# A change to a kernel

A Trainium2 kernel in raw Bass. Each change is traced through the code before it is run; then its result is given, and at the end why.

## The inputs

From the reference program:

~~~python
D_MODEL = 1024
BATCH = 1
SEQ = 256
DEPTH = 2
FOX_HEADS = 4
FOX_HEAD_DIM = 64
MOBA_HEADS = 4
MOBA_HEAD_DIM = 64
MOBA_BLOCK = 256
MOBA_TOPK = 3
MOBA_Q_CHUNK = 32
MLA_HEADS = 8
MLA_NOPE_DIM = 64
MLA_ROPE_DIM = 32
MLA_V_DIM = 64
MLA_Q_RANK = 256
MLA_KV_RANK = 128
ROPE_THETA = 10000.0
T5_BUCKETS = 32
T5_MAX_DISTANCE = 128
Q_BLOCK = 128
D_FF = -(-8 * D_MODEL // (3 * 256)) * 256
RMS_EPS = 1e-6
FOX_W = FOX_HEADS * FOX_HEAD_DIM
MOBA_W = MOBA_HEADS * MOBA_HEAD_DIM
MLA_W = MLA_HEADS * MLA_V_DIM
MIX_WIDTH = FOX_W + MOBA_W + MLA_W
IN_SIZES = (FOX_W, FOX_W, FOX_W, FOX_HEADS, MOBA_W, MOBA_W, MOBA_W, MLA_Q_RANK, MLA_KV_RANK, MLA_ROPE_DIM)
IN_WIDTH = 3 * FOX_W + FOX_HEADS + 3 * MOBA_W + MLA_Q_RANK + MLA_KV_RANK + MLA_ROPE_DIM
DEPTH_2 = 4
CHUNK = 64
N_MIXERS = 3
NORM_EPS = 1e-6
N_SUBLAYER_NORMS = 6
HG_EXPAND = 128
HG_HEADS = D_MODEL // HG_EXPAND
HG_F_DIM = HG_HEADS * HG_EXPAND
HG_V_DIM = D_MODEL // HG_HEADS
HG_BLOCK = 16
HG_MID = HG_BLOCK // 2
def setup_inputs(seed=0):
    out = dict(first_inputs(seed))
    for name, value in second_inputs(seed + 1).items():
        if name != "x":
            out[name + "_2"] = value
    return out
def setup_inputs(seed=0):
    import zlib
    import numpy as np
    out = dict(_drawn_inputs(seed))
    spreads = {}
    factors = {}
    for name, (base, spread) in spreads.items():
        noise = np.random.default_rng([zlib.crc32(name.encode()), seed]).standard_normal(out[name].shape)
        drawn = base * np.exp(spread * noise) if base else spread * noise
        out[name] = __import__('jax').numpy.asarray(drawn.astype(out[name].dtype))
    for name, factor in factors.items():
        out[name] = (out[name] * factor).astype(out[name].dtype)
    return out
~~~

## The kernel

This version passes the check below. Parts that the changes do not touch are left out, as marked.

~~~python
from contextlib import ExitStack, contextmanager
import numpy as np
import concourse.bass as bass
from concourse import mybir
F32 = mybir.dt.float32
F32R = mybir.dt.float32r
U32 = mybir.dt.uint32
ALU = mybir.AluOpType
ACT = mybir.ActivationFunctionType
AXX = mybir.AxisListType.X
P = 128
S = 256
NT = S // P
D = 1024
KD = D // P
LAYERS = 2
FF = 2816
CH = 256
# ... lines 19 to 24 left out
HD = 64
# ... lines 26 to 35 left out
DIFF_LAYER, DIFF_H = 1, 8
# ... lines 37 to 42 left out
FFN_JOBS = ({"A1": GATE_JOBS[0:1], "E2": GATE_JOBS[1:2], "A2": GATE_JOBS[2:3], "E3": GATE_JOBS[3:4],
             "A3": [(0, 0)], "E4": [(0, 1), (0, 2)], "A4": [(0, 3)], "E5": [(0, 4)], "A5": [(0, 5)], "E6": [(0, 6), (0, 7)],
             "A6": [(1, 0)], "E7": [(1, 1)], "A7": [(1, 2)], "E8": [(1, 3)], "A8": [(1, 4)], "E9": [(1, 5)], "A9": [(1, 6)],
# ... lines 46 to 51 stand in the diff
SUM_ROWS = (64, 0, 96, 32)
GROUPS = {"fox": (0, 0, 256), "moba": (1, 256, 512), "mla": (2, 512, 1024)}
# ... lines 54 to 87 left out
class Steps:
# ... lines 89 to 93 left out
    def step(self, name, sem=None, by=1):
        sem = sem or self.own
        key = sem.name
        self.count[key] = self.count.get(key, 0) + by
        if name:
            self.table[name] = (sem, self.count[key], tuple(i for i, _, _ in self.loops))
        return by
# ... lines 101 to 104 left out
    def at(self, name, back=0):
        if name not in self.table:
            return 1
        sem, value, where = self.table[name]
        mine = {i: reg for i, reg, _ in self.loops}
        for i in where:
            if i not in mine:
                value += (self.trips[i] - 1) * self.per.get((i, sem.name), 0)
        if back:
            value -= back * self.per.get((self.loops[-1][0], sem.name), 0)
        for i in where:
            if i in mine:
                value = mine[i] * self.per.get((i, sem.name), 0) + value
        return value
    def units(self, value, which, ring=None):
# ... lines 120 to 126 left out
    def loop(self, name, turns, units):
        self.trips[name] = turns
        before, r, n = dict(self.count), self.r, self.n
# ... lines 130 to 139 left out
def program(nc, A, out, table, per, trips):
    ctx = ExitStack()
    with ctx:
# ... lines 143 to 151 left out
        h_hi = sb("h_hi", [P, KD, S], F32R)
        h_lo = sb("h_lo", [P, KD, S], F32R)
# ... lines 154 to 156 left out
        ones = sb("ones", [P, P])
        stat = sb("stat", [P, 4, 8])
# ... lines 159 to 163 left out
        at = [0]
        def m(shape):
            n = int(np.prod(shape))
            v = M[:, at[0]:at[0] + n]
            at[0] += n
            assert at[0] <= M.shape[1], at[0]
            names = "abcd"[:len(shape)]
            if len(shape) == 1:
                return v
            return v.rearrange(f"p ({' '.join(names)}) -> p {' '.join(names)}", **dict(zip(names[1:], shape[1:])))
        C_MIX, C_FFN, C_GROUP, C_QLAT, C_KVLAT, C_C = 0, 8, 16, 24, 26, 27
        C_MIXA, C_MIXB, C_FFNA, C_FFNB = 40, 48, 56, 64
        C_SUB = 72
        C_LB, C_GN, C_SUBLN, C_PSCALE, C_LBV, C_OML, C_SUBS = 168, 200, 202, 203, 212, 228, 244
        B = [ctx.enter_context(nc.psum_tensor(f"B{i}", [P, 512], F32)) for i in range(4)]
        Yt = ctx.enter_context(nc.psum_tensor("Y", [P, NT, D], F32))
        B += [Yt[:, i // 2, (i % 2) * 512:(i % 2) * 512 + 512] for i in range(4)]
        B = [b[:, :] for b in B]
# ... lines 182 to 184 left out
        vector_step, gpsimd_step = sem("vector_step"), sem("gpsimd_step")
# ... lines 186 to 190 left out
        unit_multiplied = sem("unit_multiplied")
# ... lines 192 to 200 left out
        def shape3(v, k):
            return v.rearrange("p (k n) -> p k n", k=k)
# ... lines 203 to 226 left out
        at[0] = 0
# ... lines 228 to 243 left out
        at[0] = 0
        dbias = m([DIFF_H, S])
        cdist = m([S])
        dq, dk = m([DIFF_H, S]), m([2 * DIFF_H, S])
        dv = m([NT, D])
# ... lines 249 to 252 left out
        o_hi = [a_hi[:, 0:2, :]] + [h_hi[:, 2 * u:2 * u + 2, :] for u in range(1, 4)]
# ... lines 254 to 265 stand in the diff
        def wrows(w, r0, k):
# ... lines 267 to 277 left out
        input_of = dict(zip(names, ["F1"] + names))
# ... lines 279 to 284 stand in the diff
        def jobs_of(p):
            return FFN_JOBS[int(p[1])] if p[0] == "F" else {}
        def job_number(p, place, i):
            before = sum(len(j) for j in FFN_JOBS[0].values()) if p == "F1" else 0
# ... lines 289 to 299 left out
        def _(sp):
# ... lines 301 to 317 left out
            def ffn(p, wgu, wdn):
                def jobs(place):
                    for n, (what, i) in enumerate(jobs_of(p).get(place, ()), job_number(p, place, 0) or 0):
# ... lines 321 to 325 left out
                        if what == "gate":
                            c = 2 * ADA_W + D
                            src = A["w_ada"][int(p[1])][2 * i * P:2 * i * P + 2 * P, c:c + D].rearrange("(k p) n -> p k n", p=P)
                            sp.dma_start(shape3(job_raw[slot], 2), src).then_inc(job_loaded[slot], 16)
# ... lines 330 to 404 left out
        def _(pe):
# ... lines 406 to 417 left out
            def stationary(o, name, ready=None, kt=KD):
                hi, lo = unit()
                for c in range(2):
                    for k in range(kt):
                        if ready and c == 0 and k % 4 == 0:
                            pe.wait_ge(vector_step, st.at(f"{ready}.h{NT - 1}.{k // 4}"))
                        s = slice(k * CH + c * P, k * CH + c * P + P)
# ... lines 425 to 433 stand in the diff
                            mm = mm3(o, lh[:, k, t * P:t * P + P], ll[:, k, t * P:t * P + P], hi[:, s], lo[:, s],
                                     k == 0, k == kt - 1)
                mm.then_inc(unit_multiplied, st.step(name, unit_multiplied))
            def into_y(name, lh, ll, first, last):
# ... lines 438 to 450 left out
            def into_y_pair(p, names, parts, first, last, before, between=0):
                units = []
                for t in range(NT):
                    for i, (lh, ll) in enumerate(parts):
                        if t == 0:
                            units.append(unit())
# ... lines 457 to 463 stand in the diff
                        mm.then_inc(tensor_step, st.step(f"{p}.y0"))
                if last:
                    st.alias(f"{p}.y1", names[1])
            def turned_input(p, t):
                pe.wait_ge(vector_step, st.at(f"{input_of[p]}.x{t}"))
                for k in range(KD):
# ... lines 470 to 475 stand in the diff
                    units.append(unit())
                    if i == 0:
                        work(*units[i], 0, p)
                    else:
                        work(*units[i], 0, None, lambda: turned_input(p, 1))
# ... lines 481 to 490 stand in the diff
                        pe.wait_ge(vector_step, st.at(f"{p}.xn{t}.{k // 4}"))
# ... lines 492 to 497 left out
            def whole_input(p):
                for t in range(NT):
                    transposes(p, xn, t)
            def first_pair(p, works, turned=False):
                units = []
                if not turned:
                    transposes(p, xn, 0)
                for i, (work, name) in enumerate(works):
                    units.append(unit())
                    work(*units[i], 0, p if i == 0 else None)
                    if i == 0 and not turned:
                        transposes(p, xn, 1)
                for i, (work, name) in enumerate(works):
                    work(*units[i], 1, p if i == 0 else None)\
                        .then_inc(unit_multiplied, st.step(name, unit_multiplied))
            def by_tokens(o, n):
                def work(hi, lo, t, ready, halfway=None):
                    for k in range(KD):
                        if halfway and k == KD // 2:
                            halfway()
                        if ready and k % 4 == 0:
                            pe.wait_ge(vector_step, st.at(f"{ready}.h{t}.{k // 4}"))
                        s = slice(k * n, k * n + n)
                        mm = mm3(o[:, t * n:t * n + n], h_hi[:, k, t * P:t * P + P], h_lo[:, k, t * P:t * P + P],
                                 hi[:, s], lo[:, s], k == 0, k == KD - 1)
                    return mm
                return work
# ... lines 525 to 539 left out
            def ffn(p, after=lambda c: None):
# ... lines 541 to 553 left out
                def last_inputs(t, i):
                    if t == 0:
                        pe.wait_ge(vector_step, st.at(f"{p}.{(names[-1], 'last')[i]}.act"))
# ... lines 557 to 583 left out
            def mixer1(l):
# ... lines 585 to 589 left out
                def at(e):
                    st.r = first + MIX_LOADS[l].index(e)
# ... lines 592 to 645 left out
                def turn(j):
                    pe.wait_ge(scalar_step, st.at(f"{p}.e{j}"))
                    if j:
                        pe.wait_ge(scalar_step, st.at(f"{p}.pT{j - 1}"))
                    for b in range(3):
                        mm = pe.transpose(B[2][:, b * P:b * P + P], ssb[:, j % 3, b * P:b * P + P], ident[:, :])
                    mm.then_inc(tensor_step, st.step(f"{p}.t{j}"))
# ... lines 653 to 759 left out
            def sum_columns(name, src, o):
                for k in range(src.shape[1] // P):
                    mm = pe.matmul(o[:, k:k + 1], src[:, k * P:k * P + P], ones[:, 0:1], start=True, stop=True)
                mm.then_inc(tensor_step, st.step(name))
            def hgrn(p):
                def stationary_unit(u, e, c):
# ... lines 766 to 775 stand in the diff
                    if c == 3:
# ... lines 777 to 781 left out
                    for h in range(2):
                        for t in range(NT):
                            ts = slice(t * P, t * P + P)
# ... lines 785 to 794 left out
                    for i in range(4):
# ... lines 796 to 800 left out
                        pe.matmul(B[bx][:, half], key_32[:, i, :], query_32[:, i, :], start=True, stop=True)
# ... lines 802 to 807 stand in the diff
                        hh = 2 * c + h
                        mm = pe.matmul(B[bs][:, 2 * P + h * P:2 * P + h * P + P], ksT[:, h, :],
# ... lines 810 to 824 left out
                def turn(g):
                    pe.wait_ge(vector_step, st.at(f"{p}.on{2 * g + 1}"))
                    if g == 0:
                        pe.wait_ge(vector_step, st.at(f"{p}.og2"))
                        pe.wait_ge(vector_step, st.at(f"{p}.S02"))
                        pe.wait_ge(vector_step, st.at(f"{p}.atm2"))
                    for t in range(NT):
                        b = hgrn_bank(t, g)
                        for k in range(4 * g, 4 * g + 4):
# ... lines 834 to 843 stand in the diff
                moving_unit(2, "v", 0)
                moving_unit(3, "g", 0)
                for c in range(1, 4):
# ... lines 847 to 860 stand in the diff
                def half(e, c):
                    b = B[{"q2": 1, "q3": 1, "q1": 1, "q0": 2, "k1": 2, "k2": 2, "k3": 2}.get(e, 0)]
                    if c == 0:
                        units[e] = unit()
                        before = {"k0": "v0", "q1": "v1", "k1": "q0", "v2": "k0", "q2": "q1", "k2": "k1", "v3": "v2",
                                  "q3": "q2", "k3": "k2"}.get(e)
                        if before:
                            pe.wait_ge(st.sem_of(f"{p}.{before}.ev"), st.at(f"{p}.{before}.ev"))
                    (moving_half if e[0] == "v" else stationary_half)(b, units[e], c, f"{p}.{e}" if c else None)
                def scores(j):
                    h, t = divmod(j, 2)
                    w = (t + 1) * P
# ... lines 873 to 879 stand in the diff
                    for g in range(2):
                        mm = pe.matmul(B[(4 if j < 12 else 0) + j % 2][:, g * S:g * S + w], dq[:, h, t * P:t * P + P],
                                       dk[:, 2 * h + g, 0:w], start=True, stop=True)
                    mm.then_inc(tensor_step, st.step(f"{p}.s{j}"))
                def turn(j):
                    t = j % 2
                    pe.wait_ge(vector_step, st.at(f"{p}.w{j}"))
                    if j >= 1:
                        pe.wait_ge(scalar_step, st.at(f"{p}.pT{j - 1}"))
                    for k in range(t + 1):
                        mm = pe.transpose(B[6 if j < 12 else 2][:, (t + k) * P:(t + k) * P + P], dw[:, t, k * P:k * P + P], ident[:, :])
                    mm.then_inc(tensor_step, st.step(f"{p}.t{j}"))
# ... lines 892 to 913 left out
                def out_tile(u, t):
# ... lines 915 to 922 left out
                    mm = into_y_tile(t, *units[u], o_hi[u], o_lo[u], u == 0, u == 3, next_of[p] if t == 1 and u == 3 else None)
                    if t:
# ... lines 925 to 931 stand in the diff
                dense = {0: ("q1a", "q1b"), 1: ("k1a",), 2: ("k1b",), 3: ("v2a", "v2b"), 4: ("q2a",), 5: ("q2b",),
# ... lines 933 to 948 left out
                for t in range(NT):
# ... lines 950 to 958 stand in the diff
                    for c in range(2):
                        for k in range(2):
                            s = slice((2 * g + k) * CH + c * P, (2 * g + k) * CH + c * P + P)
                            mm = mm3(B[g][:, c * S:c * S + S], hi[:, s], lo[:, s], h_hi[:, 2 * g + k, :],
# ... lines 963 to 1023 left out
        def _(act):
# ... lines 1025 to 1031 left out
            def copy(out, in_, scale=1.0):
                return act.activation(out, in_, ACT.Copy, scale=scale)
            def square(name, i, src):
                st.apart()
# ... lines 1036 to 1042 stand in the diff
                    to_h(p, 0)
                    act.wait_ge(st.sem_of(f"{post}.y1"), st.at(f"{post}.y1"))
# ... lines 1045 to 1060 left out
                if p:
                    to_h(p, 0)
                    if post:
# ... lines 1064 to 1069 stand in the diff
                    act.wait_ge(tensor_step, st.at(f"{p}.tr{t}.{g}"))
                    for k in range(4 * g, 4 * g + 4):
                        i = act.activation(h_hi[:, k, t * P:t * P + P],
                                           B[4 + 2 * t + k // 4][:, (k % 4) * P:(k % 4) * P + P], ACT.Identity,
                                           scale=a(k), bias=b(k) if b else 0.0)
                    i.then_inc(scalar_step, st.step(f"{p}.hh{t}.{g}"))
            def ffn(p, lead, after=lambda c: None):
                def body(tag, prev, before=True):
# ... lines 1078 to 1084 left out
                    elif folded(p):
                        act.wait_ge(gpsimd_step, st.at(f"{p}.rs"))
# ... lines 1087 to 1092 left out
                    if folded(p) and not before:
                        act.wait_ge(tensor_step, st.at(f"{p}.inverse"))
                        copy(inverse_row, B[3][:, 0:S]).then_inc(scalar_step, st.step(f"{p}.inverse.ev"))
# ... lines 1096 to 1098 left out
                    else:
                        act.wait_ge(tensor_step, st.at(f"{p}.{tag}.turned"))
# ... lines 1101 to 1115 left out
                act.wait_ge(unit_multiplied, st.at(f"{p}.last.gate"))
                if folded(p):
                    act.wait_ge(vector_step, st.at(f"{p}.last.scaled"))
                act.activation(tmp[:, 0:2 * S], gate_scaled if folded(p) else B[0], ACT.Silu).then_inc(scalar_step, st.step(f"{p}.last.silu"))
                hi(2 * D)
                act.wait_ge(vector_step, st.at(f"{p}.last.mul"))
                act.activation(h_hi[:, 0:2, :].rearrange("p a b -> p (a b)"), tmp[:, 2 * S:4 * S], ACT.Copy)\
                    .then_inc(scalar_step, st.step(f"{p}.last.ahi"))
# ... lines 1124 to 1132 left out
            def mixer1(l):
# ... lines 1134 to 1161 left out
                for k in range(3):
                    i = act.activation(a_hi[:, k, :], B[4 + k // 2][:, (k % 2) * S:(k % 2) * S + S], ACT.Copy,
                                       scale=col[:, C_QLAT + k:C_QLAT + k + 1])
# ... lines 1165 to 1195 left out
                def move_queries(g):
                    act.wait_ge(tensor_step, st.at(f"{p}.ctq{g}"))
                    copy(qcT[0:MLA_QK, 2 * g:2 * g + 2, :], shape3(B[6][0:MLA_QK, :], 2)).then_inc(scalar_step, st.step(f"{p}.cq{g}"))
# ... lines 1199 to 1245 left out
            def hgrn(p):
# ... lines 1247 to 1256 left out
                def queries(c):
# ... lines 1258 to 1260 left out
                    copy(hq[:, :, :], shape3(B[1], 2)).then_inc(scalar_step, st.step(f"{p}.q{c}.ev"))
                    follow()
                def values(c):
                    act.wait_ge(unit_multiplied, st.at(f"{p}.v{c}"))
                    copy(hv[:, :, c * CH:c * CH + CH], shape3(B[2], 2)).then_inc(scalar_step, st.step(f"{p}.v{c}.ev"))
                    follow()
                def gate(c):
                    act.wait_ge(unit_multiplied, st.at(f"{p}.g{c}"))
                    act.activation(hg[:, :, c * CH:c * CH + CH], shape3(B[3], 2), ACT.Sigmoid).then_inc(scalar_step, st.step(f"{p}.g{c}.sig"))
# ... lines 1270 to 1275 left out
                def decays(c):
# ... lines 1277 to 1283 left out
                    act.activation(f(k_r[i]), f(hd), ACT.Exp, scale=-1.0).then_inc(scalar_step, st.step(f"{p}.er{c}"))
# ... lines 1285 to 1288 left out
                def turn_keys(c):
# ... lines 1290 to 1292 left out
                    copy(f(ksT), B[3 if c == 3 else 7][:, 0:2 * P]).then_inc(scalar_step, st.step(f"{p}.ksT{c}"))
# ... lines 1294 to 1298 left out
                def turned(g):
                    for t in range(NT):
                        act.wait_ge(tensor_step, st.at(f"{p}o.tr{t}.{g}"))
                        for k in range(4 * g, 4 * g + 4):
                            i = act.activation(h_hi[:, k, t * P:t * P + P], B[hgrn_bank(t, g)][:, (k % 4) * P:(k % 4) * P + P],
                                               ACT.Identity, scale=col[:, C_GN + int(p[0]) // 3:C_GN + int(p[0]) // 3 + 1])
                        i.then_inc(scalar_step, st.step(f"{p}o.hh{t}.{g}"))
# ... lines 1306 to 1318 left out
                turned(0)
                squares(3)
# ... lines 1321 to 1332 stand in the diff
                    if j >= 2:
                        act.wait_ge(tensor_step, st.at(f"{p}.o{j - 2}"))
                    s = slice(t * P, (2 * t + 1) * P)
                    copy(dpT[:, t:2 * t + 1, :].rearrange("p a b -> p (a b)"), B[6 if j < 12 else 2][:, s]).then_inc(scalar_step, st.step(f"{p}.pT{j}"))
# ... lines 1337 to 1345 left out
                def squares(u):
                    act.wait_ge(tensor_step, st.at(f"{p}.o{4 * u + 3}"))
                    copy(do[:, :, u * CH:u * CH + CH], shape3(B[3], 2)).then_inc(scalar_step, st.step(f"{p}.oc{u}"))
# ... lines 1349 to 1351 left out
                def to_out(u):
                    act.wait_ge(tensor_step, st.at(f"{p}.oT{u}"))
                    if u == 1:
                        act.wait_ge(unit_multiplied, st.at(f"{p}.k3"))
# ... lines 1356 to 1373 stand in the diff
                    if s in (7, 11, 15):
# ... lines 1375 to 1386 left out
            def pooling(p):
                def to_group(g):
# ... lines 1389 to 1397 stand in the diff
                to_group(POOL_ORDER[3])
                for g in POOL_ORDER:
                    act.wait_ge(st.sem_of(f"{p}o.tr{g}"), st.at(f"{p}o.tr{g}"))
                    for k in (2 * g, 2 * g + 1):
                        i = act.activation(h_hi[:, k, :], B[g][:, (k % 2) * S:(k % 2) * S + S], ACT.Identity,
                                           scale=col[:, C_PSCALE + k:C_PSCALE + k + 1])
# ... lines 1404 to 1430 left out
            for h in range(4):
                copy(t5_rows[:, h, :], B[h][:, 0:T5_W]).then_inc(scalar_step, st.step("t5.ev"))
# ... lines 1433 to 1436 left out
            copy(col[:, 0:27], B[2][:, 0:27]).then_inc(scalar_step, st.step("L0.col"))
            act.wait_ge(tensor_step, st.at("V.T"))
            copy(col[:, C_SUB:C_SUB + 96], B[0][:, 0:96]).then_inc(scalar_step, st.step("V.col"))
            act.wait_ge(tensor_step, st.at("W.T"))
            copy(col[:, C_LB:C_LB + 43], B[1][:, 0:43]).then_inc(scalar_step, st.step("W.col"))
# ... lines 1442 to 1447 left out
            def between_chunks(c):
                if c == 1:
                    act.wait_ge(tensor_step, st.at("L1.T"))
                    copy(col[:, 0:27], B[2][:, 0:27]).then_inc(scalar_step, st.step("L1.col"))
# ... lines 1452 to 1473 left out
        def _(dve):
# ... lines 1475 to 1484 left out
            def ts(o, i, a, b, op0=ALU.mult, op1=ALU.add):
                return dve.tensor_scalar(o, i, a, b, op0, op1) if b is not None else \
# ... lines 1487 to 1492 stand in the diff
                    ts(xn[:, t, g * 512:g * 512 + 512], x[:, t, g * 512:g * 512 + 512], stat[:, 2, t:t + 1], None)\
                        .then_inc(vector_step, st.step(f"{p}.xn{t}.{g}"))
            def boundary(done, p, n=0, factor=1.0, lead=0):
                def post_norm(t):
# ... lines 1497 to 1500 left out
                    dve.scalar_tensor_tensor(tmp[:, :], Yt[:, t, :], stat[:, 2, 4 + t:5 + t], post[n][:, :],
                                             ALU.mult, ALU.mult)
                    dve.drain()
# ... lines 1504 to 1510 stand in the diff
                    to_h(p, 1)
# ... lines 1512 to 1537 left out
            def ffn(p, lead, after=lambda c: None):
# ... lines 1539 to 1557 left out
                def scaled(tag):
                    if folded(p):
                        dve.wait_ge(unit_multiplied, st.at(f"{p}.{tag}.gate"))
                        if tag == "second":
                            dve.wait_ge(scalar_step, st.at(f"{p}.inverse.ev"))
# ... lines 1563 to 1649 left out
                def at(e):
                    st.r = first + MIX_LOADS[l].index(e)
# ... lines 1652 to 1792 left out
            def hgrn(p):
# ... lines 1794 to 1827 left out
                def products(c):
# ... lines 1829 to 1832 left out
                    tt(flat(k_r[i]), flat(k_r[i]), flat(hk), ALU.mult).then_inc(vector_step, st.step(f"{p}.qk{c}"))
                    dve.wait_ge(scalar_step, st.at(f"{p}.e{c}"))
                    tt(flat(k_s[i]), flat(k_s[i]), flat(hk), ALU.mult).then_inc(vector_step, st.step(f"{p}.k_s{c}"))
                    tt(flat(q_i[i]), flat(e_b), flat(hq), ALU.mult).then_inc(vector_step, st.step(f"{p}.q_i{c}"))
                    dve.wait_ge(vector_step, st.at(f"{p}.q_i{c}"))
                    full = [P, 2, NHB, HB]
                    tt(q_x[i].rearrange("p a (b i) -> p a b i", i=HB),
                       q_i[i][:, :, P:2 * P].rearrange("p a (b i) -> p a b i", i=HB),
                       start_fall.unsqueeze(3).to_broadcast(full), ALU.mult).then_inc(vector_step, st.step(f"{p}.qx{c}"))
                def masked(c):
                    bi, bx = (0, 2) if c == 3 else (4, 6)
                    dve.wait_ge(tensor_step, st.at(f"{p}.a{c}"))
                    if c:
                        dve.wait_ge(tensor_step, st.at(f"{p}.o{c - 1}"))
                    dve.copy_predicated(flat(atm), intra.bitcast(U32), B[bi]).then_inc(vector_step, st.step(f"{p}.near{c}"))
                    dve.wait_ge(tensor_step, st.at(f"{p}.far{c}"))
                    dve.wait_ge(vector_step, st.at(f"{p}.near{c}"))
                    regions = (B[1 if c == 3 else 5][:, 0:2 * P], B[bx][:, 0:2 * P], B[bx][:, 2 * P:4 * P])
                    for n, (w, far) in enumerate(zip((16, 32, 64), regions)):
                        if n:
                            dve.wait_ge(vector_step, st.at(f"{p}.level{c}.{n - 1}"))
                        late = flat(atm).rearrange("p (b two j) -> p b two j", two=2, j=w)[:, :, 1, :]
                        shape = lambda v: v.rearrange("p (b j) -> p b j", j=w)
                        dve.copy_predicated(late, shape(cross[:, n, :].bitcast(U32)), shape(far)).then_inc(vector_step, st.step(f"{p}.level{c}.{n}"))
                    st.alias(f"{p}.atm{c}", f"{p}.level{c}.2")
                def state(c):
                    dve.wait_ge(tensor_step, st.at(f"{p}.s{c}"))
                    if c:
                        dve.wait_ge(tensor_step, st.at(f"{p}.o{c - 1}"))
                    ts(flat(S0), B[3 if c == 3 else 7][:, 2 * P:4 * P], 1.0, None).then_inc(vector_step, st.step(f"{p}.S0{c}"))
                def heads_of(c):
                    return ho[:, :, c * CH:c * CH + CH].rearrange("p t (h d) -> p t h d", h=2)
                def gated(c):
# ... lines 1866 to 1870 left out
                    ts(hstat[:, 4:8], hstat[:, 0:4], 1.0 / P, EPS).then_inc(vector_step, st.step(f"{p}.oms{c}"))
# ... lines 1872 to 1876 left out
                def gate(c):
                    dve.wait_ge(scalar_step, st.at(f"{p}.g{c}.sig"))
                    tt(hg[:, :, c * CH:c * CH + CH], hg[:, :, c * CH:c * CH + CH], shape3(B[3], 2), ALU.mult).then_inc(vector_step, st.step(f"{p}.g{c}.ev"))
                def turned(g):
                    gn = col[:, C_GN + layer:C_GN + layer + 1]
                    for t in range(NT):
                        dve.wait_ge(scalar_step, st.at(f"{p}o.hh{t}.{g}"))
                        for k in range(4 * g, 4 * g + 4):
                            i = dve.scalar_tensor_tensor(h_lo[:, k, t * P:t * P + P], B[hgrn_bank(t, g)][:, (k % 4) * P:(k % 4) * P + P],
                                                         gn, h_hi[:, k, t * P:t * P + P].bitcast(F32), ALU.mult, ALU.subtract)
                        i.then_inc(vector_step, st.step(f"{p}o.h{t}.{g}"))
# ... lines 1888 to 1890 left out
                for c in range(4):
# ... lines 1892 to 1902 left out
                    gate(c)
# ... lines 1904 to 1913 stand in the diff
                rest_out()
            def diff(p):
# ... lines 1916 to 1923 left out
                dve.wait_ge(gpsimd_step, st.at(f"{p}.zero"))
# ... lines 1925 to 1932 stand in the diff
                lam_init = 0.8 - 0.6 * float(np.exp(-0.3 * DIFF_LAYER))
                dve.wait_ge(scalar_step, st.at(f"{p}.lamexp"))
                tt(lam2[:, 4:5], lam2[:, 3:4], lam2[:, 2:3], ALU.subtract)
# ... lines 1936 to 1966 left out
                def normed(u):
# ... lines 1968 to 1970 left out
                    tt(v, v, r.unsqueeze(3).to_broadcast([P, NT, 2, P]), ALU.mult).then_inc(vector_step, st.step(f"{p}.on{u}"))
                def to_out(u):
# ... lines 1973 to 1980 stand in the diff
                        normed(s // 4 - 2)
# ... lines 1982 to 1996 left out
                lo(LEAD)
# ... lines 1998 to 2007 stand in the diff
                        tt(nxt[:, :, d:S], cur[:, :, d:S], cur[:, :, 0:S - d], ALU.add)
                        ts(nxt[:, :, 0:d], cur[:, :, 0:d], 1.0, None)
# ... lines 2010 to 2014 left out
                    tt(ppT[:, 2 * g:2 * g + 2, :], nxt, u, ALU.subtract).then_inc(vector_step, st.step(f"{p}.pp{g}"))
# ... lines 2016 to 2045 left out
            def lower_bounds_in():
# ... lines 2047 to 2052 left out
                for i in range(4):
                    tt(lb(i), lb(i), mx, ALU.subtract).then_inc(vector_step, st.step("lb.in"))
# ... lines 2055 to 2078 left out
            for v, even, odd in ((qf, 96, 32), (kf, HD, 0)):
                dve.memset(v[even:even + 1, 0:4:2, :], 1.0)
                dve.memset(v[odd:odd + 1, 1:4:2, :], 1.0).then_inc(vector_step, st.step("ones"))
# ... lines 2082 to 2127 left out
        def _(pool):
            st = steps(pool, gpsimd_step)
            def rms(name, after, i0, i1, n, i2=1):
# ... lines 2131 to 2133 left out
                pool.tensor_scalar(stat[:, 1, a], stat[:, 0, a], 1.0 / n, EPS, ALU.mult, ALU.add).then_inc(gpsimd_step, st.step(f"{name}.ms"))
# ... lines 2135 to 2146 left out
            def boundary(post, p):
                for t in range(NT):
                    if folded(post):
# ... lines 2150 to 2158 stand in the diff
                        d = pool.tensor_scalar(inverse_diagonal[:, t * P:t * P + P], ident[:, :], stat[:, 2, t:t + 1], 0.0, ALU.mult, ALU.add)
                    d.then_inc(gpsimd_step, st.step(f"{p}.diagonal"))
                    pool.tensor_scalar(stat[:, 3, 0:2], stat[:, 1, 0:2], EPS, 0.0, ALU.mult, ALU.add).then_inc(gpsimd_step, st.step(f"{p}.eps"))
# ... lines 2162 to 2180 left out
            def mixer1(l):
# ... lines 2182 to 2185 left out
                for n, i0, w in (("q", 0, CH), ("k", 1, P)):
                    pool.wait_ge(scalar_step, st.at(f"{p}.sqk1"))
                    st.apart()
                    pool.tensor_scalar(stat[:, 1, i0:4:2], stat[:, 0, i0:4:2], 1.0 / w, EPS, ALU.mult, ALU.add).then_inc(gpsimd_step, st.step(f"{p}.lms{n}"))
                pool.wait_ge(gpsimd_step, st.at(f"{p}.lmsk"))
                st.apart()
                pool.tensor_tensor(stat[:, 2, 0:4], stat[:, 1, 0:4], half_power[:, 0:4], ALU.pow).then_inc(gpsimd_step, st.step(f"{p}.rsl"))
# ... lines 2193 to 2375 left out
~~~

## The check

Each version is built for the chip and then run in the instruction-level simulator with its race detector on. The run must end, and the outputs must be finite and agree with the reference within bounds. A version can fail by a data race, a semaphore race, a deadlock, NaN or inf, wrong values, a read of memory that it has not written, or a refusal by the build. The simulator fills memory that was never written with NaN and refuses most reads of bytes that still belong to an earlier tile.

## Change 1, to the kernel above

~~~diff
--- before.py
+++ after.py
@@ -46,6 +46,7 @@
              "E10": [(1, 7)]},
             {"A1": GATE_JOBS[0:1], "A2": GATE_JOBS[1:2], "A3": GATE_JOBS[2:3], "A4": GATE_JOBS[3:4]})
 POOL_ORDER = (3, 2, 1, 0)
+UNSCALED_MIXERS = ('1m', '2m')
 DIFF_UNITS = ("v0", "v1", "q0", "k0", "q1", "k1", "v2", "q2", "k2", "v3", "q3", "k3")
 MIX_COLUMNS = {"uq": 2 * 768, "ukv0": 512, "ukv1": 512, "v_f": KD * (CH + 4)}
 HEADS = [("fox", h) for h in range(4)] + [("mla", h) for h in range(8)] + [("moba", h) for h in range(4)]
@@ -254,12 +255,14 @@
         o_lo = [a_lo[:, 0:2, :]] + [h_lo[:, 2 * u:2 * u + 2, :] for u in range(1, 4)]
         lamrow = m([4, HD])
         lam2 = m([16])
+        diff_row = m([S])
         do = xn
         at[0] = 0
         counts = m([4, S])
         pu = m([KD, S])
         ps_a = [m([2, S]) for _ in range(2)]
         ppT = m([KD, S])
+        pool_row = m([S])
         rows_c, rows_v, rows_w = (tmp[:, i * P:i * P + P] for i in range(3))
         def cols(w, c0, n):
             return w[:, c0:c0 + n].rearrange("(k p) n -> p k n", p=P)
@@ -279,6 +282,8 @@
         next_of = {p: n for n, p in input_of.items()}
         def folded(p):
             return p is not None and p[0] not in "MF" and p[1] in "ab"
+        def unscaled(p):
+            return folded(p) or p in UNSCALED_MIXERS
         inverse_row = xn[:, 0, 0:S]
         inverse_diagonal = xn[:, 1, 0:S]
         gate_scaled = xn[:, 0, 2 * S:4 * S]
@@ -425,9 +430,11 @@
                         mm = mm3(o[:, c * S:c * S + S], hi[:, s], lo[:, s], h_hi[:, k, :], h_lo[:, k, :],
                                  k == 0, k == kt - 1)
                 mm.then_inc(unit_multiplied, st.step(name, unit_multiplied))
-            def moving(os, name, n, lh, ll, kt, stride):
+            def moving(os, name, n, lh, ll, kt, stride, halfway=None):
                 hi, lo = unit()
                 for t in range(NT):
+                    if halfway and t:
+                        halfway()
                     for c, (o, w) in enumerate(os[t]):
                         for k in range(kt):
                             s = slice(k * stride + c * 512, k * stride + c * 512 + w)
@@ -457,7 +464,7 @@
                             st.r += between if i == 0 else 0
                         before(t, i)
                         mm = into_y_tile(t, *units[i], lh, ll, first and i == 0, last and i == 1,
-                                         next_of.get(p) if last and t == 1 and i == 1 and folded(next_of.get(p)) else None)
+                                         next_of.get(p) if last and t == 1 and i == 1 and unscaled(next_of.get(p)) else None)
                         if t:
                             mm.then_inc(unit_multiplied, st.step(names[i], unit_multiplied))
                     if last and t == 0:
@@ -470,6 +477,11 @@
                     mm = pe.transpose(B[4 + 2 * t + k // 4][:, (k % 4) * P:(k % 4) * P + P], x[:, t, k * P:k * P + P], ident[:, :])
                     if k % 4 == 3:
                         mm.then_inc(tensor_step, st.step(f"{p}.tr{t}.{k // 4}"))
+            def spread_inverse(p, bank):
+                pe.wait_ge(gpsimd_step, st.at(f"{p}.diagonal"))
+                for t in range(NT):
+                    mm = pe.matmul(bank[:, t * P:t * P + P], ones[:, :], inverse_diagonal[:, t * P:t * P + P], start=True, stop=True)
+                mm.then_inc(tensor_step, st.step(f"{p}.inverse"))
             def first_pair_folded(p, works):
                 units = []
                 for i, (work, name) in enumerate(works):
@@ -481,10 +493,7 @@
                 for i, (work, name) in enumerate(works):
                     work(*units[i], 1, p if i == 0 else None)\
                         .then_inc(unit_multiplied, st.step(name, unit_multiplied))
-                pe.wait_ge(gpsimd_step, st.at(f"{p}.diagonal"))
-                for t in range(NT):
-                    mm = pe.matmul(B[3][:, t * P:t * P + P], ones[:, :], inverse_diagonal[:, t * P:t * P + P], start=True, stop=True)
-                mm.then_inc(tensor_step, st.step(f"{p}.inverse"))
+                spread_inverse(p, B[3])
             def transposes(p, src, t, name="xn"):
                 for k in range(KD):
                     if name == "xn" and k % 4 == 0:
@@ -766,10 +775,10 @@
                     if c:
                         pe.wait_ge(st.sem_of(f"{p}.{e}{c - 1}.ev"), st.at(f"{p}.{e}{c - 1}.ev"))
                     stationary(B[u], f"{p}.{e}{c}", p if c == 0 and e == "f" else None)
-                def moving_unit(u, e, c):
+                def moving_unit(u, e, c, halfway=None):
                     if c:
                         pe.wait_ge(st.sem_of(f"{p}.{e}{c - 1}.ev"), st.at(f"{p}.{e}{c - 1}.ev"))
-                    moving([[(B[u][:, t * CH:t * CH + CH], CH)] for t in range(NT)], f"{p}.{e}{c}", CH, h_hi, h_lo, KD, CH)
+                    moving([[(B[u][:, t * CH:t * CH + CH], CH)] for t in range(NT)], f"{p}.{e}{c}", CH, h_hi, h_lo, KD, CH, halfway)
                 def scores(c):
                     bi, bx, bs = (0, 2, 3) if c == 3 else (4, 6, 7)
                     pe.wait_ge(vector_step, st.at(f"{p}.qk{c}"))
@@ -802,6 +811,8 @@
                         mm = pe.matmul(B[bx][:, 2 * P + i * P // 2:2 * P + i * P // 2 + P // 2], key_64[:, i, :], query_64[:, i, :],
                                        start=True, stop=True)
                     mm.then_inc(tensor_step, st.step(f"{p}.far{c}"))
+                def state_product(c):
+                    bs = 3 if c == 3 else 7
                     pe.wait_ge(scalar_step, st.at(f"{p}.ksT{c}"))
                     pe.wait_ge(scalar_step, st.at(f"{p}.v{c}.ev"))
                     for h in range(2):
@@ -834,10 +845,14 @@
                             mm = pe.transpose(B[b][:, (k % 4) * P:(k % 4) * P + P], ho[:, t, k * P:k * P + P], ident[:, :])
                         mm.then_inc(tensor_step, st.step(f"{p}o.tr{t}.{g}"))
                 def out_pair(u):
+                    def before(t, i):
+                        if t == 1 and i == 0 and u == 0:
+                            turn(1)
+                        if i == 0:
+                            pe.wait_ge(vector_step, st.at(f"{p}o.h{t}.{u // 2}"))
                     into_y_pair(p, (f"{p}.out{u}", f"{p}.out{u + 1}"),
                                 [(h_hi[:, 2 * v:2 * v + 2, :], h_lo[:, 2 * v:2 * v + 2, :]) for v in (u, u + 1)],
-                                u == 0, u == 2,
-                                lambda t, i: None if i else pe.wait_ge(vector_step, st.at(f"{p}o.h{t}.{u // 2}")))
+                                u == 0, u == 2, before)
                 whole_input(p)
                 stationary_unit(0, "f", 0)
                 stationary_unit(1, "q", 0)
@@ -847,14 +862,14 @@
                     stationary_unit(0, "f", c)
                     stationary_unit(1, "q", c)
                     scores(c - 1)
-                    moving_unit(2, "v", c)
+                    moving_unit(2, "v", c, lambda: state_product(c - 1))
                     outputs(c - 1)
                     moving_unit(3, "g", c)
                 scores(3)
+                state_product(3)
                 turn(0)
                 outputs(3)
                 out_pair(0)
-                turn(1)
                 out_pair(2)
             def diff(p):
                 units = {}
@@ -873,7 +888,7 @@
                     if j >= 2:
                         pe.wait_ge(vector_step, st.at(f"{p}.m{j - 2}"))
                     if j % 4 == 0:
-                        pe.wait_ge(scalar_step, st.at(f"{p}.q{j // 4}.ev"))
+                        pe.wait_ge(vector_step, st.at(f"{p}.q{j // 4}.ev"))
                         pe.wait_ge(vector_step, st.at(f"{p}.k{j // 4}.ev"))
                     if j == 12:
                         pe.wait_ge(scalar_step, st.at(f"{p}.v3.ev"))
@@ -925,7 +940,7 @@
                         mm.then_inc(unit_multiplied, st.step(f"{p}.out{u}", unit_multiplied))
                     elif u == 3:
                         mm.then_inc(tensor_step, st.step(f"{p}.y0"))
-                first_pair(p, ((by_tokens(B[0], CH), f"{p}.v0"), (by_tokens(B[1], CH), f"{p}.v1")))
+                first_pair_folded(p, ((by_tokens(B[0], CH), f"{p}.v0"), (by_tokens(B[1], CH), f"{p}.v1")))
                 for e in ("q0", "k0"):
                     half(e, 0)
                     half(e, 1)
@@ -950,9 +965,11 @@
                     out_tile(3, t)
                 st.alias(f"{p}.y1", f"{p}.out3")
             def pooling(p):
-                whole_input(p)
+                turned_input(p, 1)
                 for u in POOL_ORDER:
                     stationary(B[u], f"{p}.p{u}", p if u == POOL_ORDER[0] else None)
+                    if u == POOL_ORDER[0]:
+                        spread_inverse(p, B[4])
                 hi, lo = unit()
                 for g in POOL_ORDER:
                     pe.wait_ge(vector_step, st.at(f"{p}.pt{g}"))
@@ -1036,7 +1053,7 @@
                 act.drain()
                 act.activation(junk[:, 0:src.shape[-1]], src, ACT.Square, accum_out=stat[:, 0, i:i + 1]).then_inc(scalar_step, st.step(name))
             def boundary(post, p, prev=None, lead=0):
-                if folded(p):
+                if unscaled(p):
                     act.wait_ge(st.sem_of(f"{post}.y0"), st.at(f"{post}.y0"))
                     square(f"{post}.psq0", 4, Yt[:, 0, :])
                     hi(lead)
@@ -1064,6 +1081,13 @@
                         act.wait_ge(vector_step, st.at(f"{prev}1"))
                         square(f"{p}.sq1", 1, x[:, 1, :])
                     to_h(p, 1)
+            def by_token(out, bank):
+                for t in range(NT):
+                    mm = act.activation(out[:, t, :], bank[:, t * CH:t * CH + CH], ACT.Identity, scale=stat[:, 2, t:t + 1])
+                return mm
+            def move_inverse(p, out, bank):
+                act.wait_ge(tensor_step, st.at(f"{p}.inverse"))
+                copy(out, bank[:, 0:S]).then_inc(scalar_step, st.step(f"{p}.inverse.ev"))
             def to_h(p, t, a=None, b=None):
                 a, b = gains(p) if a is None else (a, b)
                 for g in range(2):
@@ -1321,12 +1345,9 @@
                 turned(1)
                 rest_out()
             def diff(p):
-                def move_queries(u):
-                    act.wait_ge(unit_multiplied, st.at(f"{p}.q{u}"))
-                    copy(dq[:, 2 * u:2 * u + 2, :], shape3(B[2 if u == 0 else 1], 2), scale=HD ** -0.5).then_inc(scalar_step, st.step(f"{p}.q{u}.ev"))
                 def move_values(u):
                     act.wait_ge(unit_multiplied, st.at(f"{p}.v{u}"))
-                    copy(dv[:, :, u * CH:u * CH + CH], shape3(B[1 if u == 1 else 0], 2)).then_inc(scalar_step, st.step(f"{p}.v{u}.ev"))
+                    by_token(dv[:, :, u * CH:u * CH + CH], B[1 if u == 1 else 0]).then_inc(scalar_step, st.step(f"{p}.v{u}.ev"))
                 def move_turned(j):
                     t = j % 2
                     act.wait_ge(tensor_step, st.at(f"{p}.t{j}"))
@@ -1356,18 +1377,17 @@
                     act.activation(o_hi[u], shape3(B[(7, 7, 0, 1)[u]], 2), ACT.Identity,
                                    scale=col[:, C_SUBS:C_SUBS + 1]).then_inc(scalar_step, st.step(f"{p}.ohh{u}"))
                 hi(KD * CH)
+                act.wait_ge(gpsimd_step, st.at(f"{p}.rs"))
                 move_values(0)
                 hi(KD * CH)
                 move_values(1)
+                move_inverse(p, diff_row, B[3])
                 act.wait_ge(vector_step, st.at(f"{p}.lamsum"))
                 act.activation(lam2[:, 2:4], lam2[:, 0:2], ACT.Exp).then_inc(scalar_step, st.step(f"{p}.lamexp"))
                 hi(KD * CH)
-                move_queries(0)
                 hi(KD * CH)
                 for s in range(18):
-                    if s in (1, 6, 11):
-                        move_queries(s // 5 + 1)
-                    elif s in (4, 9):
+                    if s in (4, 9):
                         move_values(s // 4 + 1)
                     if s in (8, 12, 16):
                         to_out(s // 4 - 2)
@@ -1389,9 +1409,10 @@
                     act.wait_ge(vector_step, st.at(f"{p}.pp{g}"))
                     copy(h_hi[:, 2 * g:2 * g + 2, :], ppT[:, 2 * g:2 * g + 2, :]).then_inc(scalar_step, st.step(f"{p}.pth{g}"))
                 for u in POOL_ORDER:
+                    if u == POOL_ORDER[0]:
+                        move_inverse(p, pool_row, B[4])
                     hi(KD * CH)
-                    act.wait_ge(unit_multiplied, st.at(f"{p}.p{u}"))
-                    copy(pu[:, 2 * u:2 * u + 2, :], shape3(B[u], 2)).then_inc(scalar_step, st.step(f"{p}.p{u}.ev"))
+                act.wait_ge(unit_multiplied, st.at(f"{p}.p{POOL_ORDER[3]}"))
                 for g in POOL_ORDER[:3]:
                     to_group(g)
                 hi(2 * D)
@@ -1487,6 +1508,8 @@
                     dve.tensor_scalar(o, i, a, None, op0)
             def tt(o, a, b, op):
                 return dve.tensor_tensor(o, a, b, op)
+            def spread(row, parts, k=2):
+                return row[parts, :].unsqueeze(1).to_broadcast([parts.stop - parts.start, k, S])
             def pre(p, t):
                 dve.wait_ge(gpsimd_step, st.at(f"{p}.rs{t}"))
                 for g in range(2):
@@ -1504,7 +1527,7 @@
                     dve.scalar_tensor_tensor(x[:, t, :], tmp[:, :], factor, x[:, t, :], ALU.mult, ALU.add)\
                         .then_inc(vector_step, st.step(f"{done}.x{t}"))
                 post_norm(0)
-                if folded(p):
+                if unscaled(p):
                     lo(lead)
                     to_h(p, 0)
                     post_norm(1)
@@ -1904,10 +1927,10 @@
                     follow()
                     if c:
                         normed(c - 1)
+                masked(3)
+                state(3)
+                turned(0)
                 lo(2 * D)
-                masked(3)
-                turned(0)
-                state(3)
                 gated(3)
                 normed(3)
                 turned(1)
@@ -1925,8 +1948,13 @@
                 def move_keys(u):
                     dve.wait_ge(unit_multiplied, st.at(f"{p}.k{u}"))
                     b = B[0 if u == 0 else 2]
-                    ts(dk[0:HD, 4 * u:4 * u + 4:2, :], shape3(b[0:HD, :], 2), 1.0, None)
-                    ts(dk[HD:P, 4 * u + 1:4 * u + 4:2, :], shape3(b[HD:P, :], 2), 1.0, None).then_inc(vector_step, st.step(f"{p}.k{u}.ev"))
+                    tt(dk[0:HD, 4 * u:4 * u + 4:2, :], shape3(b[0:HD, :], 2), spread(diff_row, slice(0, HD)), ALU.mult)
+                    tt(dk[HD:P, 4 * u + 1:4 * u + 4:2, :], shape3(b[HD:P, :], 2), spread(diff_row, slice(HD, P)), ALU.mult)\
+                        .then_inc(vector_step, st.step(f"{p}.k{u}.ev"))
+                def move_queries(u):
+                    dve.wait_ge(unit_multiplied, st.at(f"{p}.q{u}"))
+                    dve.scalar_tensor_tensor(dq[:, 2 * u:2 * u + 2, :], shape3(B[2 if u == 0 else 1], 2), HD ** -0.5,
+                                             spread(diff_row, slice(0, P)), ALU.mult, ALU.mult).then_inc(vector_step, st.step(f"{p}.q{u}.ev"))
                 lo(KD * CH)
                 lo(KD * CH)
                 lo(KD * CH)
@@ -1973,8 +2001,12 @@
                     dve.wait_ge(scalar_step, st.at(f"{p}.ohh{u}"))
                     dve.scalar_tensor_tensor(o_lo[u], shape3(B[(7, 7, 0, 1)[u]], 2), col[:, C_SUBS:C_SUBS + 1],
                                              o_hi[u].bitcast(F32), ALU.mult, ALU.subtract).then_inc(vector_step, st.step(f"{p}.oh{u}"))
+                dve.wait_ge(scalar_step, st.at(f"{p}.inverse.ev"))
+                move_queries(0)
                 move_keys(0)
                 for s in range(19):
+                    if s in (1, 6, 11):
+                        move_queries(s // 5 + 1)
                     if s in (3, 7, 12):
                         move_keys((s + 1) // 4)
                     if s in (8, 12, 16):
@@ -1998,10 +2030,14 @@
             def pooling(p):
                 dve.wait_ge(vectors_loaded, st.at(f"{p}.const"))
                 def pooled(g, last):
-                    dve.wait_ge(scalar_step, st.at(f"{p}.p{g}.ev"))
                     if last is not None:
                         dve.wait_ge(vector_step, st.at(f"{p}.pp{last}"))
+                    else:
+                        dve.wait_ge(scalar_step, st.at(f"{p}.inverse.ev"))
+                    dve.wait_ge(unit_multiplied, st.at(f"{p}.p{g}"))
                     u = cur = pu[:, 2 * g:2 * g + 2, :]
+                    tt(u, shape3(B[g], 2), spread(pool_row, slice(0, P)), ALU.mult).then_inc(vector_step, st.step(f"{p}.p{g}.ev"))
+                    dve.wait_ge(vector_step, st.at(f"{p}.p{g}.ev"))
                     d, i = 1, 0
                     while d < POOL_WINDOWS[g]:
                         nxt = ps_a[i % 2]
@@ -2150,9 +2186,9 @@
                         folded_rms(post, t)
                     elif post:
                         rms(f"{post}.prs{t}", f"{post}.psq{t}", 4 + t, 5 + t, D)
-                    if p and not folded(p):
+                    if p and not unscaled(p):
                         rms(f"{p}.rs{t}", f"{p}.sq{t}", t, t + 1, D)
-                if folded(p):
+                if unscaled(p):
                     rms(f"{p}.rs", f"{p}.sq1", 0, 2, D)
                     pool.wait_ge(gpsimd_step, st.at(f"{p}.rs"))
                     for t in range(NT):
~~~

### Trace

1. Hunks in order.
   - `UNSCALED_MIXERS` names '1m' and '2m'.
   - `diff_row` and `pool_row` add 256 floats (1 KiB) each to arena M.
   - `unscaled` joins `folded`.
   - `moving` gains `halfway`.
   - `into_y_pair` turns the next input early for unscaled inputs.
   - `spread_inverse` is factored out, taking a bank.
   - hgrn: `state_product` leaves `scores` and runs halfway through the v unit. `turn(1)` moves inside `out_pair(0)`. DVE reorders `masked(3)`, `state(3)`, `turned(0)` and `lo(2 * D)`.
   - diff: `first_pair_folded` replaces `first_pair`. Queries move to DVE and values are scaled per token.
   - pooling: `turned_input(p, 1)`, the inverse in B[4], `pu` written by DVE.
   - ACT, DVE and Pool boundaries take the folded branch for `unscaled(p)`.

2. `spread_inverse` in pooling writes B[4], which also received the turned input of token tile 0. Is B[4] still being read? The call follows `stationary(B[3], ...)`, which waited on `h1.0` and `h1.1`. DVE finishes tile 0 before tile 1, and each `h` follows ACT's `hh`. The B[4] readers are done. The diagonal is made by Pool and awaited through `{p}.diagonal`.

3. Pooling data. `pooled(3, None)` waits `inverse.ev` and `p3`, writes `u` from B[3] times the row, and waits its own `.ev`. Groups 2, 1, 0 wait for the previous `pp`. `to_group` overwrites h_hi only after ACT's wait on `p0`, the last reader unit. Token factors act along the free axis of `[P, 2, S]`, which matches the row. Each DVE operation has one PSUM input and a row at the same start partition. This place holds.

4. diff data. `move_queries(0)` reads B[2], `move_keys(0)` reads B[0], and both follow DVE's wait for `inverse.ev`. ACT writes `diff_row` from B[3] first. `dk` uses partitions 0:64 and 64:128 with matching row slices. `scores` now waits `vector_step` for `q.ev`, and `half` uses `st.sem_of`, so it follows the move. `by_token` reads `stat[:, 2, t]` after `{p}.rs`. In the printed lines nothing reads a row early.

5. hgrn `state_product(c - 1)` runs between t=0 and t=1 of `v{c}`. For c=1 it writes B[7] columns 256:512 while v uses B[2]; for the final call it writes B[3]. The old code already waited `ksT{c-1}` before `v{c}`, so ACT produces it without needing `v{c}`. No new cycle appears.

6. hgrn `turn(1)` now runs after only `h0.0`. Could it overwrite a bank that tile 1 of `turned(0)` still reads? It first waits `on3`. DVE runs `turned(0)`, `lo(2 * D)`, `gated(3)`, `normed(3)` in that order, so `on3` covers both tiles, and ACT's reads precede DVE's. Both out units were needed before `turn(1)` already. This closes.

7. diff `first_pair_folded` needs closer work. For i=0 it takes the v0 unit and runs token tile 0. For i=1 it executes `units.append(unit())` and then `work(*units[i], 0, None, lambda: turned_input(p, 1))`. The transposes giving `1m.tr1.*` therefore come only after PE holds v1's weights and has run k=0..3 of them. The old `first_pair` put `transposes(p, xn, 1)` after v0 and before taking v1.

8. Which engine supplies v1's weights, and when? ACT's `hi` and DVE's `lo` prepare units in order. ACT's diff body begins `hi(KD * CH)`, then waits `rs`, then `move_values(0)`, and so on. These follow the boundary, whose `to_h(p, 1)` waits `{p}.tr1.g`. If only v0 was prepared before the boundary ends, ACT waits for tr1 while PE waits for v1. DVE's boundary likewise ends its h work before `lo(KD * CH)`.

9. How many units are prepared ahead of a mixer? Call sites are left out. Pooling can be counted: PE takes p3, p2, p1, p0 and one projection unit, five of width KD*CH. ACT's pooling body has four `hi(KD * CH)` in `for u in POOL_ORDER`, then `hi(2 * D)`. So one unit comes from before it. The bodies keep their counts in this change, so the boundary cannot have gained a unit without unbalancing them.

10. Applied to diff: with one unit ahead, the four `hi(KD * CH)` are v1, q0, k0, q1, one ahead of PE's v0, v1, q0, k0. That suited the old `first_pair`, which needed only v0 before tr1. Folded FFNs get a further unit through `hi(lead)`, placed before `to_h(p, 0)`. Nothing printed gives 1m that second unit.

11. Following it: PE finishes v0 tile 0 and stops at `unit()` for v1. ACT is at `to_h('1m', 1)` waiting for `1m.tr1.0`, and its `hi` for v1 lies behind that. The transposes lie behind PE's stop. Pooling escapes because `turned_input(p, 1)` comes before its first `unit()`.

12. Weighing: the data paths, banks and hgrn reorders close. The remaining fault is the cycle among PE, ACT and DVE at the start of diff. It would occur on every schedule, provided 1m has one unit ahead as pooling does; the omitted call sites leave some doubt. The forecast is a hang in sublayer 1m.

Verdict before the run: it deadlocks (chance of passing: 36 in 100).

### Result

The version passed the check. It also gave the right result on a Trainium2 chip.

## Why change 1 passed

A near version failed with a data race:

~~~text
RaceCondition: Single-core race (core 0)
READ(h_hi) without proper synchronization with prior op WRITE(h_hi) which is Activation instruction #1074, but this READ is only synchronized with Activation instructions through #1071.
Prior Instruction I-15501 : ACT Activation wait:S[vector_step]>=572 out=[dt.float32r@h_hi_set+1536:[[2048, 128], [1, 512]]] in=[dt.float32@M_set+5632:[[19932, 128], [1, 512]], 0, 1, 0] func=ActivationFunctionType.Copy  update:S[scalar_step]++1
[cut]
~~~

From that version to this one:

~~~diff
--- before.py
+++ after.py
@@ -1413,4 +1413,5 @@
                         move_inverse(p, pool_row, B[4])
                     hi(KD * CH)
+                act.wait_ge(unit_multiplied, st.at(f"{p}.p{POOL_ORDER[3]}"))
                 for g in POOL_ORDER[:3]:
                     to_group(g)
~~~

The place most easily broken is pooling's reuse of `h_hi`. The old ACT loop waited `{p}.p{u}` for each unit before its `copy`; those waits left with the copies. `to_group` still waits `{p}.pp{g}`, but DVE reaches `pp3` after only unit p3, while p2, p1 and p0 still read all of `h_hi`. The line that holds is `act.wait_ge(unit_multiplied, st.at(f"{p}.p{POOL_ORDER[3]}"))`. `POOL_ORDER[3]` is 0, the last of the four units, and the Trainium skill's TensorE page states that matmuls complete in program order, so one wait covers all four.

The near version lacks only that line. Its message names the write: `h_hi` from element 1536, 512 long, which is `2*g*256` with g=3, the first `to_group`. The source, M+5632, is `ppT` at 4096 (1024+2048+1024) plus 1536. The reader is not named; it is likely a PE matmul of p2, p1 or p0.

The rule is that an engine's compute overwrite must wait for the last reader on each other engine. It comes from the code and the message.

The trace in hindsight. Steps 9 to 12 went wrong in holding that 1m has only one unit ahead; step 8's conditional is sound, but its condition was not met. Step 10 says "Nothing printed gives 1m that second unit". Yet ACT's boundary prints `if unscaled(p):` followed by `hi(lead)` before any `to_h`, and DVE's prints `lo(lead)`. `UNSCALED_MIXERS` now sends 1m down that branch, so preparation of another unit before the tile 1 wait was provided for. The value of `lead` at that call was not printed. An unseen argument was turned into the forecast of a cycle, though step 12 admitted some doubt.

Step 9's count is also weak: `KD * CH` and `2 * D` are both 2048, so four `hi(KD * CH)` and one `hi(2 * D)` could be five units. The better evidence for at least one unit ahead is that `move_inverse(p, pool_row, B[4])` precedes the first `hi` and needs p3 multiplied. Step 3 correctly closed the `h_hi` reuse. The hang in sublayer 1m does not exist in the passing version.

To carry over. When copies move to another engine, list the waits that leave with them and check that the old engine's next overwrite of the matmul input still waits for the last unit reading it. A suspected cycle that rests on an unprinted argument is a doubt, not a finding.
